# A change to a kernel

A Trainium2 kernel in Tile. Each change is traced through the code before it is run; then its result is given, and at the end why.

## The inputs

From the reference program:

~~~python
D_MODEL = 1024
BATCH = 1
SEQ = 512
DEPTH = 2
GRID_W = 64
CTX_LEN = 256
CHUNK = 128
A_GROUPS = 4
A_W = D_MODEL // 2
A_GROUP_DIM = A_W // A_GROUPS
B_HEAD_DIM = 64
B_W = D_MODEL // 2
B_HEADS = B_W // B_HEAD_DIM
WIN_H = 8
WIN_W = 16
MIX_IN = 2 * A_W + 3 * B_W
MIX_OUT = A_W + B_W
CONV_K = 31
CONV_W = D_MODEL
FFN = 4 * D_MODEL
N_EVEN = (DEPTH + 1) // 2
N_ODD = DEPTH // 2
EPS = 1e-6
NEG = -1e30
kernel_name = "hybrid_gmlp_natten_conformer_dit"
_drawn_inputs = setup_inputs
def setup_inputs(seed: int = 0) -> dict:
    key = jax.random.key(seed)
    ks = jax.random.split(key, 24)
    f32 = jnp.float32
    nrm = lambda k, shape, s: jax.random.normal(k, shape, f32) * s
    D = D_MODEL
    return {
        "x": nrm(ks[0], (BATCH, SEQ, D), 1.0),
        "c": nrm(ks[1], (BATCH, D), 1.0),
        "ctx": nrm(ks[2], (BATCH, CTX_LEN, D), 1.0),
        "c_ctx": nrm(ks[3], (D,), 1.0),
        "w_mod": nrm(ks[4], (DEPTH, D, 6 * D), 0.5 * D ** -0.5),
        "b_mod": nrm(ks[5], (DEPTH, 6 * D), 0.02),
        "norm_g": 1.0 + nrm(ks[6], (DEPTH, 2, D), 0.05),
        "w_in": nrm(ks[7], (N_EVEN, D, MIX_IN), D ** -0.5),
        "w_out": nrm(ks[8], (N_EVEN, MIX_OUT, D), MIX_OUT ** -0.5),
        "ln_v_g": 1.0 + nrm(ks[9], (N_EVEN, A_W), 0.05),
        "w_sp": nrm(ks[10], (N_EVEN, A_GROUPS, CHUNK, CHUNK), CHUNK ** -0.5),
        "b_sp": 1.0 + nrm(ks[11], (N_EVEN, A_GROUPS, CHUNK), 0.1),
        "rpb": nrm(ks[12], (N_EVEN, B_HEADS, 2 * WIN_H - 1, 2 * WIN_W - 1), 0.1),
        "w_pw1": nrm(ks[13], (N_ODD, D, 2 * CONV_W), D ** -0.5),
        "b_pw1": nrm(ks[14], (N_ODD, 2 * CONV_W), 0.02),
        "w_dw": nrm(ks[15], (N_ODD, CONV_K, CONV_W), CONV_K ** -0.5),
        "b_dw": nrm(ks[16], (N_ODD, CONV_W), 0.02),
        "ln_c_g": 1.0 + nrm(ks[17], (N_ODD, CONV_W), 0.05),
        "ln_c_b": nrm(ks[18], (N_ODD, CONV_W), 0.02),
        "w_pw2": nrm(ks[19], (N_ODD, CONV_W, D), CONV_W ** -0.5),
        "b_pw2": nrm(ks[20], (N_ODD, D), 0.02),
        "w_ff1": nrm(ks[21], (DEPTH, D, FFN), D ** -0.5),
        "w_ff2": nrm(ks[22], (DEPTH, FFN, D), FFN ** -0.5),
        "final_g": 1.0 + nrm(ks[23], (D,), 0.05),
    }
def setup_inputs(seed=0):
    import zlib
    import numpy as np
    out = dict(_drawn_inputs(seed))
    spreads = {}
    factors = {'ctx': 129.424,
     'ln_v_g': 7.194,
     'b_sp': 3.472,
     'rpb': 52.464,
     'b_pw1': 8.0,
     'b_dw': 8.0,
     'ln_c_g': 6.062,
     'ln_c_b': 28.23,
     'b_pw2': 8.0,
     'c_ctx': 8.0}
    for name, (base, spread) in spreads.items():
        noise = np.random.default_rng([zlib.crc32(name.encode()), seed]).standard_normal(out[name].shape)
        drawn = base * np.exp(spread * noise) if base else spread * noise
        out[name] = __import__('jax').numpy.asarray(drawn.astype(out[name].dtype))
    for name, factor in factors.items():
        out[name] = (out[name] * factor).astype(out[name].dtype)
    return out
~~~

## The kernel

This version passes the check below. Parts that the changes do not touch are left out, as marked.

~~~python
import math
from collections import deque
from contextlib import ExitStack
import numpy as np
import concourse.bass as bass
import concourse.tile as tile
from concourse import mybir
from concourse._compat import with_exitstack
F32 = mybir.dt.float32
F32R = mybir.dt.float32r
AF = mybir.ActivationFunctionType
ALU = mybir.AluOpType
AX = mybir.AxisListType
P = 128
D = 1024
KC = D // P
T = 512
TC = 256
H = T // 2
EPS = 1e-6
NEG = -1e30
CONV_K = 31
PAD = CONV_K // 2
VECTOR_CONV = (1, 2, 3)
V_BMOD = 0
V_NG = V_BMOD + 96
V_FG = V_NG + 32
V_LNV = V_FG + 8
V_BPW1 = V_LNV + 4
V_WDW = V_BPW1 + 16
V_BDW = V_WDW + 8 * CONV_K
V_LCG = V_BDW + 8
V_LCB = V_LCG + 8
V_BPW2 = V_LCB + 8
NV = V_BPW2 + 8
C_ID = 0
C_ANTI = C_ID + P
C_HEAD = C_ANTI + P
C_TAP = C_HEAD + 2
C_MASK = C_TAP + 32
NC_ = C_MASK + 3 * 256
KSTART = [0, 8, 24, 32]
KKIND = [0, 1, 1, 2]
SHIFT = [0, -8, -8, -16]
@with_exitstack
def body(ctx: ExitStack, tc: tile.TileContext, I: dict, out: bass.AP):
    nc = tc.nc
    act, dve, pool, pe, sync = nc.scalar, nc.vector, nc.gpsimd, nc.tensor, nc.sync
    ctx.enter_context(tc.manual_schedule())
    cp = ctx.enter_context(tc.tile_pool(name="consts", bufs=1))
    wp = ctx.enter_context(tc.tile_pool(name="weights", bufs=1))
    bp = ctx.enter_context(tc.tile_pool(name="blocks", bufs=1))
    pp = ctx.enter_context(tc.tile_pool(name="psum", bufs=8, space=bass.MemoryType.PSUM))
    uid = [0]
    def nm(s):
        uid[0] += 1
        return f"{s}_{uid[0]}"
    def bank():
        return pp.tile([P, 512], F32, tag="ps", name=nm("ps"))
    def blk(dt=F32, s="b"):
        return bp.tile([P, 512], dt, tag="blk", name=nm(s), bufs=18)
    def slot(dt=F32, cols=512, s="t"):
        return bp.tile([P, cols], dt, tag="tmp", name=nm(s), bufs=6)
    def small(cols=8, s="sm"):
        return bp.tile([P, cols], F32, tag="small", name=nm(s), bufs=24)
    FULL = [(0, T)]
    HALVES = [(0, H), (H, T)]
    def mm3(ps, w, a, first, last):
        pe.matmul(ps, w[0], a[0], start=first, stop=False)
        pe.matmul(ps, w[1], a[0], start=False, stop=False)
        pe.matmul(ps, w[0], a[1], start=False, stop=last)
    def split(hi, lo, src, e=None, el=None):
        (e or act.copy)(hi, src)
        (el or dve).tensor_tensor(lo, src, hi.bitcast(F32), op=ALU.subtract)
    class Pieces:
        def __init__(self, parts):
            self.parts = parts
        def __getitem__(self, at):
            _, k, c = at
            return self.parts[k // 2][:, k % 2, c]
    class Weights:
        def __init__(self, srcs):
            self.srcs = srcs
            self.raws, self.his, self.extra = {}, {}, {}
            self.loaded = self.cut = self.used = self.freed = 0
        def load(self):
            n = self.loaded
            if n >= len(self.srcs):
                return
            self.loaded += 1
            t = wp.tile([P, KC, 256], F32, tag="raw", name=nm("raw"), bufs=2)
            sync.dma_start(t, self.srcs[n].rearrange("p (k c) -> p k c", c=256))
            self.raws[n] = t
        def pieces(self, n=1, el=None):
            for _ in range(n):
                i, q = divmod(self.cut, 4)
                held = sum(t not in self.extra for t in range(self.freed, i))
                if i >= self.loaded or (held > 1 and i not in self.extra):
                    return
                if q == 0:
                    if i in self.extra:
                        parts = self.extra[i]()
                    else:
                        hl = [wp.tile([P, KC, 256], F32R, tag=t, name=nm(t), bufs=2) for t in ("whi", "wlo")]
                        parts = [[t[:, 2 * j : 2 * j + 2, :] for j in range(4)] for t in hl]
                    self.his[i] = tuple(Pieces(t) for t in parts)
                hi, lo = self.his[i]
                e = (dve, pool)[q % 2] if el == "both" else el
                split(hi.parts[q], lo.parts[q], self.raws[i][:, 2 * q : 2 * q + 2, :], el=e)
                self.cut += 1
                if q == 3:
                    del self.raws[i]
                    self.load()
        def use(self):
            i = self.used
            self.used += 1
            while self.cut < 4 * (i + 1):
                before = self.cut
                self.pieces()
                assert self.cut > before
            return self.his.pop(i)
        def free(self):
            self.freed += 1
    ff_srcs = []
    for l in range(2):
        s = [I["w_ff1"][l, i] for i in range(4)]
        for g in range(1, 4):
            f1 = [I["w_ff1"][l, 4 * g + i] for i in range(4)]
            f2 = [I["w_ff2"][l, g - 1, i] for i in range(4)]
            s += [f1[0]] + (f2 + f1[1:] if g < 3 else f2[:3] + f1[1:] + f2[3:])
        ff_srcs.append(s + [I["w_ff2"][l, 3, i] for i in range(4)])
    w_in = I["w_in"]
    W = Weights([w_in[i] for i in (4, 5, 8, 9, 6, 7, 2, 3, 0, 1)] + [I["w_out"][i] for i in range(4)]
                + ff_srcs[0] + [I["w_pw1"][i] for i in range(8)] + [I["w_pw2"][i] for i in range(4)]
                + ff_srcs[1])
    aux = deque()
    def work(us):
        while aux and us > 0:
            queue = aux[0]
            cost, go = queue.popleft()
            go()
            us -= cost
            if not queue:
                aux.popleft()
            elif len(aux) > 1:
                aux[0], aux[1] = aux[1], aux[0]
    def steps(m, w, c, acts, evac, t0=0, t1=T, ks=range(KC), every=2):
        ks = list(ks)
        ps = bank()[:, : t1 - t0]
        for n, k in enumerate(ks):
            mm3(ps, (w[0][:, k, c : c + P], w[1][:, k, c : c + P]),
                (acts[k][0][:, t0:t1], acts[k][1][:, t0:t1]), n == 0, n == len(ks) - 1)
            if n % every == every - 1 and n < len(ks) - 1:
                yield
        evac(m, ps, t0, t1)
        yield
    def run(gen):
        for _ in gen:
            pass
    def together(ms, acts, evac, t0=0, t1=T, ks=range(KC), hook=None):
        ks = list(ks)
        pss = [bank()[:, : t1 - t0] for _ in ms]
        for n, k in enumerate(ks):
            a = acts[k][0][:, t0:t1], acts[k][1][:, t0:t1]
            for (m, w, c), ps in zip(ms, pss):
                pe.matmul(ps, w[0][:, k, c : c + P], a[0], start=n == 0, stop=False)
                pe.matmul(ps, w[1][:, k, c : c + P], a[0], start=False, stop=False)
            for (m, w, c), ps in zip(ms, pss):
                pe.matmul(ps, w[0][:, k, c : c + P], a[1], start=False, stop=n == len(ks) - 1)
            if hook:
                hook(n)
        return [lambda m=m, ps=ps: evac(m, ps, t0, t1) for (m, w, c), ps in zip(ms, pss)]
    def chunk(m, w, c, acts, evac, us, ks=range(KC), t0=0, t1=T, np_=2, el=None):
        ks = list(ks)
        ps = bank()[:, : t1 - t0]
        for n, k in enumerate(ks):
            mm3(ps, (w[0][:, k, c : c + P], w[1][:, k, c : c + P]),
                (acts[k][0][:, t0:t1], acts[k][1][:, t0:t1]), n == 0, n == len(ks) - 1)
        W.pieces(np_, el)
        work(us)
        evac(m, ps, t0, t1)
    ma = ExitStack()
    mpa = ma.enter_context(tc.tile_pool(name="mixer_a", bufs=1))
    def aslot(dt=F32, s="a"):
        return mpa.tile([P, 512], dt, tag="ablk", name=nm(s), bufs=12)
    cc = slot(cols=KC * 32, s="cc").rearrange("p (k m) -> p k m", m=32)
    sync.dma_start(cc, I["cc"])
    x0 = []
    for k in range(KC):
        t = aslot(s="x0")
        x0.append(t)
        sync.dma_start(t, I["xT"][:, k, :])
    st = ExitStack()
    sp = st.enter_context(tc.tile_pool(name="start", bufs=1))
    wmA = []
    def graw():
        return wp.tile([P, 2048], F32, tag="graw", name=nm("graw"), bufs=1)
    def load_wmA(i):
        w = graw() if i == 0 else sp.tile([P, 2048], F32, name=f"wmA{i}")
        sync.dma_start(w, I["wmA"][i])
        wmA.append(w.rearrange("p (k n) -> p k n", k=2))
    vec = cp.tile([P, NV], F32, name="vec")
    sync.dma_start(vec, I["vec"])
    kon = cp.tile([P, NC_], F32, name="kon")
    sync.dma_start(kon[:, :C_MASK], I["kon"][:, :C_MASK])
    for i in range(4):
        load_wmA(i)
    W.load()
    W.load()
    for i in range(4, 8):
        load_wmA(i)
    sync.dma_start(kon[:, C_MASK:], I["kon"][:, C_MASK:])
    ctile = []
    for k in range(0, KC, 2):
        t = aslot(s="ctx")
        sync.dma_start(t.rearrange("p (a b) -> p a b", b=TC), I["ctxT"][:, k : k + 2, :])
        ctile += [t[:, :TC], t[:, TC:]]
    ident = kon[:, C_ID : C_ID + P]
    anti = kon[:, C_ANTI : C_ANTI + P]
    ones = cp.tile([P, P], F32, name="ones")
    pool.memset(ones, 1.0)
    epsc = cp.tile([P, 1], F32, name="epsc")
    pool.memset(epsc, EPS)
    expo = cp.tile([P, 2], F32, name="expo")
    pool.memset(expo, -0.5)
    eps4 = cp.tile([P, 1], F32, name="eps4")
    pool.memset(eps4, 4 * EPS)
    def vcol(base, i, n=1):
        return vec[:, base + i : base + i + n]
    def preload(func):
        act.activation(small(1, "pre"), epsc, func)
    mods = {}
    class SumSq:
        def __init__(self, e=None):
            self.acc = self.late = None
            self.e = e or dve
        def add(self, src, t0, t1):
            if self.acc is None:
                self.acc = blk(s="acc")
                self.done = 0
            if self.done < t1:
                assert self.done == t0
                self.done = t1
                act.activation(self.acc[:, t0:t1], src, AF.Square)
                return
            sq = slot(cols=t1 - t0, s="sq")
            act.activation(sq, src, AF.Square)
            self.flush()
            self.late = sq, t0, t1
        def flush(self):
            if self.late:
                sq, t0, t1 = self.late
                self.e.tensor_tensor(self.acc[:, t0:t1], self.acc[:, t0:t1], sq, op=ALU.add)
                self.late = None
        def total(self, t0, t1):
            self.flush()
            self.ps = bank()[:, : t1 - t0]
            pe.matmul(self.ps, ones, self.acc[:, t0:t1], start=True, stop=True)
        def rstd(self, t0, t1):
            r = slot(cols=t1 - t0, s="rstd")
            act.activation(r, self.ps, AF.Sqrt, bias=epsc, scale=1.0 / D)
            dve.reciprocal(r, r)
            return r
    def gain(norm, s):
        t = small(8, "gs")
        dve.scalar_tensor_tensor(t, s, 1.0, vcol(V_NG, norm * 8, 8), op0=ALU.add, op1=ALU.mult)
        return t
    def modulate(items, r, alt):
        low = None
        for k, (src, gs, sh, hi, lo) in enumerate(items):
            t = slot(cols=src.shape[-1], s="t")
            dve.scalar_tensor_tensor(t, src, gs, r, op0=ALU.mult, op1=ALU.mult)
            if alt(k):
                act.activation(t, t, AF.Identity, bias=sh)
                act.copy(hi, t)
            else:
                act.activation(hi, t, AF.Identity, bias=sh)
            if low:
                low()
            def low(t=t, sh=sh, hi=hi, lo=lo, k=k):
                if alt(k):
                    pool.tensor_tensor(lo, t, hi.bitcast(F32), op=ALU.subtract)
                else:
                    dve.scalar_tensor_tensor(lo, t, sh, hi.bitcast(F32), op0=ALU.add, op1=ALU.subtract)
            yield
        low()
        yield
    def pair(s="h"):
        return blk(F32R, s + "hi"), blk(F32R, s + "lo")
    sc = blk(s="sc")[:, : KC * 32].rearrange("p (k m) -> p k m", m=32)
    act.activation(sc, cc, AF.Silu)
    ss = SumSq()
    for k in range(KC):
        ss.add(x0[k], 0, T)
    ss.total(0, T)
    r0 = ss.rstd(0, T)
    modA, gsA = [], []
    pmod = {}
    def mod_products(f, k0, k1):
        if k0 == 0:
            pmod[f] = bank()[:, :256]
        for k in range(k0, k1):
            for g in range(4):
                pe.matmul(pmod[f][32 * g : 32 * g + 32, :], sc[:, k, :],
                          wmA[4 * f + k // 2][:, k % 2, g * 256 : (g + 1) * 256],
                          start=k == 0, stop=k == KC - 1)
    def mod_columns(f):
        pm = pmod[f]
        ms = slot(cols=256, s="ms")
        act.copy(ms, pm)
        pmt = bank()[:, :256]
        for j in range(2):
            pe.transpose(pmt[:, j * P : (j + 1) * P], ms[:, j * P : (j + 1) * P], ident)
        m = cp.tile([P, 2, 2, 4], F32, name=f"modA{f}")
        gs = cp.tile([P, 2, 4], F32, name=f"gsA{f}")
        bm = vcol(V_BMOD, 0, 16).rearrange("p (s f g j) -> p f s g j", s=2, f=2, g=2)[:, f]
        for v in range(2):
            dve.tensor_tensor(
                m[:, v].rearrange("p s (g j) -> p s g j", g=2),
                pmt.rearrange("p (j s g m) -> p m s g j", j=2, s=2, g=2)[:, v], bm, op=ALU.add)
            dve.scalar_tensor_tensor(gs[:, v, :], m[:, v, 1, :], 1.0, vcol(V_NG, 4 * f, 4),
                                     op0=ALU.add, op1=ALU.mult)
        modA.append(m)
        gsA.append(gs)
    def colA(v, k):
        f, j = divmod(k, 4)
        return gsA[f][:, v, j : j + 1], modA[f][:, v, 0, j : j + 1]
    h = [pair() for _ in range(KC)]
    q0 = [bank() for _ in range(4)]
    def first_products(k0, k1):
        for k in range(k0, k1):
            for n in range(4):
                w, c = wqk[n // 2], (n % 2) * P
                mm3(q0[n], (w[0][:, k, c : c + P], w[1][:, k, c : c + P]), h[k], k == 0, k == KC - 1)
    def first_operand(f):
        return modulate([(x0[k], *colA(0, k), h[k][0], h[k][1]) for k in range(4 * f, 4 * f + 4)], r0,
                        lambda k: False)
    mod_products(0, 0, 8)
    mod_columns(0)
    mod = first_operand(0)
    next(mod)
    W.pieces(1)
    next(mod)
    W.pieces(4)
    run(mod)
    W.pieces(3)
    wqk = {0: W.use(), 1: W.use()}
    first_products(0, 3)
    mod_products(1, 0, 6)
    first_products(3, 4)
    mod_products(1, 6, 8)
    cs = SumSq(pool)
    for k in range(KC):
        cs.add(ctile[k], 0, TC)
    mod_columns(1)
    mod = first_operand(1)
    next(mod)
    cB = cp.tile([P, D], F32, name="cB")
    for i in range(2):
        pb = bank()
        for k in range(4):
            dgc = slot(cols=P, s="dgc")
            pool.tensor_scalar(dgc, ident, sc[:, 4 * i + k, 0:1], None, op0=ALU.mult)
            pe.matmul(pb[:, k * P : (k + 1) * P], ones, dgc, start=True, stop=True)
        act.copy(cB[:, i * 512 : (i + 1) * 512], pb)
    run(mod)
    st.close()
    first_products(4, 5)
    cs.total(0, TC)
    rc = cs.rstd(0, TC)
    first_products(5, 8)
    gemv_srcs = [(0, 2), (0, 3), (0, 4), (0, 5)] + [(1, q) for q in range(6)]
    for l, q in gemv_srcs:
        mods[(l, q)] = cp.tile([P, 8], F32, name=f"mod{l}{q}")
    gemv_tile = {}
    gpool = [None, 1]
    gs_ = ExitStack()
    def gemv_load(i):
        if i < 40:
            if gpool[0] and i % 2:
                t = gpool[0].tile([P, 2048], F32, tag="graw2", name=nm("graw2"), bufs=1)
            else:
                t = graw()
            sync.dma_start(t, I["wmB"][i])
            gemv_tile[i] = t
    def gemv(j):
        i, e = divmod(j, 2)
        l, q = gemv_srcs[j // 8]
        wv = gemv_tile[i][:, e * D : (e + 1) * D]
        dve.tensor_tensor_reduce(
            out=wv, in0=wv, in1=cB, scale=1.0, scalar=vcol(V_BMOD, l * 48 + q * 8 + j % 8),
            op0=ALU.mult, op1=ALU.add, accum_out=mods[(l, q)][:, j % 8 : j % 8 + 1])
        if e:
            del gemv_tile[i]
            while gpool[1] < (i + 3 if gpool[0] else i + 2):
                gemv_load(gpool[1])
                gpool[1] += 1
    def queue_gemv(j0, j1):
        jobs = [(1.2, lambda j=j: gemv(j)) for j in range(j0, j1)]
        if aux:
            aux[0].extend(jobs)
        else:
            aux.append(deque(jobs))
    mix = ExitStack()
    mp = mix.enter_context(tc.tile_pool(name="mixer", bufs=1))
    def mslot(dt=F32, s="m"):
        return mp.tile([P, 512], dt, tag="mblk", name=nm(s), bufs=14)
    def perm(t):
        return t.rearrange("p (b r c) -> p r b c", b=8, r=8)
    def tok(t):
        return t.rearrange("p (r b c) -> p r b c", b=8, r=8)
    q_s, k_s, kc_s, v_s = {}, {}, {}, {}
    def evac_qk(m, ps, t0, t1):
        kind, p_ = m
        if kind == "q":
            for e in range(2):
                t = slot(s="qt")
                act.activation(perm(t), tok(ps), AF.Copy, scale=kon[:, C_HEAD + e : C_HEAD + e + 1])
                pr = (aslot(F32R, "qh"), aslot(F32R, "ql"))
                split(pr[0], pr[1], t, dve.tensor_copy)
                q_s[2 * p_ + e] = pr
        else:
            t = slot(s="kt")
            act.copy(perm(t), tok(ps))
            pr = (mslot(F32R, "kh"), mslot(F32R, "kl"))
            split(pr[0], pr[1], t, dve.tensor_copy)
            k_s[p_] = pr
    hc = []
    for k in range(KC):
        t = mslot(F32R, "hc")
        hc.append((t[:, :TC], t[:, TC:]))
    run(modulate([(ctile[k], *colA(1, k), hc[k][0], hc[k][1]) for k in range(KC)], rc, lambda k: k % 2 == 1))
    preload(AF.Exp)
    for n in range(4):
        evac_qk(("qk"[n % 2], n // 2), q0[n], 0, T)
    def ctx_k(p_, w, c):
        ps = bank()[:, :TC]
        for k in range(KC):
            mm3(ps, (w[0][:, k, c : c + P], w[1][:, k, c : c + P]), hc[k], k == 0, k == KC - 1)
            if k == 3:
                yield
        t = mslot(F32R, "kc")
        act.copy(t[:, :TC], ps)
        dve.tensor_tensor(t[:, TC:], ps, t[:, :TC].bitcast(F32), op=ALU.subtract)
        kc_s[p_] = (t[:, :TC], t[:, TC:])
        yield
    def turn_v(m, t):
        v = mp.tile([P, 7, P], F32, tag="vtok", name=nm("vtok"), bufs=2)
        pa, pb = bank(), bank()
        for i in range(4):
            pe.transpose(pa[:, i * P : (i + 1) * P], t[:, i * P : (i + 1) * P], ident)
        for i in range(3):
            pe.transpose(pb[:, i * P : (i + 1) * P], t[:, i * P + 64 : (i + 1) * P + 64], ident)
        act.copy(v[:, 0:4, :].rearrange("p a b -> p (a b)"), pa)
        act.copy(v[:, 4:7, :].rearrange("p a b -> p (a b)"), pb[:, : 3 * P])
        v_s[m] = v
    later = deque()
    def evac_v(m, ps, t0, t1):
        t = aslot(s="vt")
        act.copy(perm(t), tok(ps))
        later.append(lambda: turn_v(m, t))
    def do_later():
        while later:
            later.popleft()()
    vc = [mp.tile([P, 512], F32, tag="vc", name=f"vc{i}", bufs=2) for i in range(2)]
    def ctx_v(i, w, n):
        ps = bank()[:, :256]
        for k in range(KC):
            hh, hl = hc[k][0][:, n * P : (n + 1) * P], hc[k][1][:, n * P : (n + 1) * P]
            pe.matmul(ps, hh, w[0][:, k, :], start=k == 0, stop=False)
            pe.matmul(ps, hl, w[0][:, k, :], start=False, stop=False)
            pe.matmul(ps, hh, w[1][:, k, :], start=False, stop=k == KC - 1)
            if k == 3:
                yield
        act.copy(vc[n][:, i * 256 : (i + 1) * 256], ps)
        yield
    def values(i):
        w = W.use()
        for e in range(2):
            yield from steps(2 * i + e, w, e * P, h, evac_v)
        yield from ctx_v(i, w, 0)
        if i == 0:
            do_later()
        yield from ctx_v(i, w, 1)
        W.free()
    def project(p_):
        w = W.use()
        yield from steps(("q", p_), w, 0, h, evac_qk)
        yield from steps(("k", p_), w, P, h, evac_qk)
        yield from ctx_k(p_, w, P)
        W.free()
    biases = mp.tile([P, 13, 256], F32, name="biases")
    pool.memset(biases[:, 12, :], 0.0)
    def load_bias(hd):
        rev = mp.tile([P, 272], F32, tag="rev", name=nm("rev"), bufs=2)
        src = I["rpb"]
        for b in range(2):
            sync.dma_start(
                rev[64 * b : 64 * b + 64, :265],
                bass.AP(src.tensor, src.offset + hd * 465 + 8 * b, [[31, 8], [1, 8], [1, 265]]))
        return rev
    def head_bias(hd, rev):
        ps = bank()
        pe.matmul(ps[:, :265], anti, rev[:, :265], start=True, stop=True)
        bt = biases[:, 3 * (hd % 4) : 3 * (hd % 4) + 3, :]
        for kind, sh in enumerate((0, -8, -16)):
            for b in range(2):
                o = 16 + sh + 16 * b
                dve.tensor_tensor(
                    bt[:, kind, 128 * b : 128 * b + 128].rearrange("p (b r c) -> p b r c", r=8, c=8),
                    ps[:, o : o + 248].rearrange("p (r w) -> p r w", w=31)[:, :, :16].rearrange(
                        "p r (b c) -> p b r c", c=8),
                    kon[:, C_MASK + kind * 256 + 128 * b : C_MASK + kind * 256 + 128 * b + 128].rearrange(
                        "p (b r c) -> p b r c", r=8, c=8),
                    op=ALU.add)
    gmv = mp.tile([P, 4, 4, 2], F32, name="gmv")
    gn, u_s = {}, {}
    def gelu2(dst, ps, n):
        t = slot(cols=n, s="gelu")
        act.activation(t, ps, AF.Square, scale=math.sqrt(0.044715))
        dve.scalar_tensor_tensor(t, t, 1.0, ps, op0=ALU.add, op1=ALU.mult)
        act.activation(t, t, AF.Tanh, scale=math.sqrt(2.0 / math.pi))
        dve.scalar_tensor_tensor(dst, t, 1.0, ps, op0=ALU.add, op1=ALU.mult)
    def gate(i):
        w = W.use()
        for n in range(4):
            ps = bank()[:, :256]
            for k in range(KC):
                hh, hl = h[k][0][:, n * P : (n + 1) * P], h[k][1][:, n * P : (n + 1) * P]
                pe.matmul(ps, hh, w[0][:, k, :], start=k == 0, stop=False)
                pe.matmul(ps, hl, w[0][:, k, :], start=False, stop=False)
                pe.matmul(ps, hh, w[1][:, k, :], start=False, stop=k == KC - 1)
                if k == 3:
                    yield
            if i == 0:
                gn[n] = mslot(s="gn")
            gt = gn[n][:, i * 256 : (i + 1) * 256]
            gelu2(gt, ps, 256)
            for e in range(2):
                bs = small(6, "bs")
                dve.bn_stats(bs, gt[:, e * P : (e + 1) * P])
                dve.bn_aggr(gmv[:, n, 2 * i + e, :], bs)
            yield
        W.free()
    def gate_norm():
        sd = mp.tile([P, 16], F32, name="gsd")
        act.activation(sd, gmv[:, :, :, 1].rearrange("p a b -> p (a b)"), AF.Sqrt, bias=eps4)
        dve.reciprocal(sd, sd)
        for n in range(4):
            for g in range(4):
                dve.tensor_scalar(gn[n][:, g * P : (g + 1) * P], gn[n][:, g * P : (g + 1) * P],
                                  gmv[:, n, g, 0:1], sd[:, 4 * n + g : 4 * n + g + 1],
                                  op0=ALU.subtract, op1=ALU.mult)
    def evac_u(m, ps, t0, t1):
        u_s[m] = mslot(s="u")
        gelu2(u_s[m], ps, T)
    def content(i):
        w = W.use()
        for e in range(2):
            yield from steps(2 * i + e, w, e * P, h, evac_u)
        W.free()
    units = [(p_, j) for p_ in range(4) for j in range(4)]
    sm, pts, po, yb, tot = {}, {}, {}, {}, {}
    def scores(u):
        p_, j = units[u]
        b0 = KSTART[j] // 8
        if j == 0:
            tot[p_] = mp.tile([P, 8], F32, tag="tot", name=nm("tot"), bufs=2)
        kk = tuple(k_s[p_][i][:, b0 * 64 : b0 * 64 + 256] for i in range(2))
        pss = []
        for e in range(2):
            hd = 2 * p_ + e
            ps = bank()
            qh = tuple(q_s[hd][i][:, j * P : (j + 1) * P] for i in range(2))
            mm3(ps[:, :256], qh, kk, True, True)
            mm3(ps[:, 256:], qh, kc_s[p_], True, True)
            pss.append(ps)
        res = []
        for e in range(2):
            hd = 2 * p_ + e
            s = mp.tile([P, 512], F32, tag="s", name=nm("s"), bufs=4)
            t = small(4, "st")
            kind = 3 * (hd % 4) + KKIND[j]
            dve.tensor_tensor_reduce(
                out=s.rearrange("p (a b) -> p a b", b=256), in0=pss[e].rearrange("p (a b) -> p a b", b=256),
                in1=biases[:, kind : 13 : 12 - kind, :], scale=-1.0, scalar=3e38,
                op0=ALU.add, op1=ALU.min, accum_out=t[:, 0:1])
            act.activation(s, s, AF.Exp, bias=t[:, 0:1], scale=-1.0, accum_out=tot[p_][:, 4 * e + j : 4 * e + j + 1])
            res.append(s)
        sm[u] = res
    def turn(u):
        pts[u] = []
# ... lines 593 to 595 left out
        for e in range(2):
# ... lines 597 to 600 left out
            t = mp.tile([P, 512], F32, tag="pt", name=nm("pt"), bufs=2)
            (dve.tensor_copy if e else act.copy)(t, pt)
            pts[u].append(t)
        del sm[u]
    def weigh(u):
        p_, j = units[u]
        if j == 0:
            po[p_] = bank()
        b0 = KSTART[j] // 8
        i0 = b0 // 2 if b0 % 2 == 0 else 4 + b0 // 2
        for i in range(4):
            for e in range(2):
                hd = 2 * p_ + e
                lv = v_s[p_][:, i0 + i, e * 64 : e * 64 + 64] if i < 2 else vc[i - 2][:, hd * 64 : hd * 64 + 64]
                pe.matmul(po[p_][e * 64 : e * 64 + 64, j * P : (j + 1) * P], lv,
                          pts[u][e][:, i * P : (i + 1) * P], start=i == 0, stop=i == 3)
        del pts[u]
        if j == 3:
            pr = bank()
            for i in range(4):
                for e in range(2):
                    pe.matmul(pr[64 * e : 64 * e + 64, i * P : (i + 1) * P],
                              tot[p_][:, 4 * e + i : 4 * e + i + 1].to_broadcast([P, 64]), ident,
                              start=True, stop=True)
            rs = slot(s="rs")
            act.copy(rs, pr)
            b = aslot(s="yb")
            dve.tensor_tensor(tok(b), perm(po[p_]), perm(rs), op=ALU.mult)
            yb[p_] = b
    revs = {hd: load_bias(hd) for hd in range(2)}
    gemv_load(0)
    queue_gemv(0, 24)
    run(ctx_k(0, wqk[0], P))
    W.free()
    W.pieces(4)
    run(ctx_k(1, wqk[1], P))
    W.free()
    for n, _ in enumerate(values(0)):
        if n in (2, 4):
            head_bias(n // 2 - 1, revs.pop(n // 2 - 1))
        W.pieces(1)
        if n % 3 == 2:
            work(1)
    gate_in = {}
    def filling():
        yield from values(1)
        yield from project(2)
        yield from project(3)
        for name, s in (("bsp", I["b_sp"].partition_broadcast(P)), ("wsp", I["w_spT"])):
            gate_in[name] = mslot(s=name).rearrange("p (g q) -> p g q", q=P)
            sync.dma_start(gate_in[name], s)
        yield from gate(0)
        yield from gate(1)
        yield from content(0)
        yield from content(1)
    fill = filling()
    nfill = [0]
    def more(n):
        for _ in range(n):
            if next(fill, 1) is None:
                nfill[0] += 1
            W.pieces(1)
    NU = len(units)
    for u in range(NU):
        scores(u)
        more(1)
        if u >= 2:
            weigh(u - 2)
        more(1)
        p_, j = units[u]
        if u >= 1:
            turn(u - 1)
        if p_ < 3 and j in (0, 1):
            revs[2 * p_ + 2 + j] = load_bias(2 * p_ + 2 + j)
        if p_ < 3 and j in (1, 2):
            head_bias(2 * p_ + 1 + j, revs.pop(2 * p_ + 1 + j))
        more(1)
        work(1)
        if u in (7, 11):
            later.popleft()()
        if u >= 8:
            more(1)
    weigh(NU - 2)
    turn(NU - 1)
    more(2)
    weigh(NU - 1)
    gate_norm()
    more(100)
    y = {}
    for p_ in range(4):
        y[4 + p_] = pair(s="y")
        split(y[4 + p_][0], y[4 + p_][1], yb[p_])
    for g in range(4):
        ps = bank()
        for n in range(4):
            pe.matmul(ps[:, n * P : (n + 1) * P], gn[n][:, g * P : (g + 1) * P], gate_in["wsp"][:, g, :],
                      start=True, stop=True)
        s = slot(s="sg")
        dve.scalar_tensor_tensor(
            s.rearrange("p (n q) -> p n q", q=P), ps.rearrange("p (n q) -> p n q", q=P),
            vcol(V_LNV, g), gate_in["bsp"][:, g : g + 1, :].to_broadcast([P, 4, P]), op0=ALU.mult, op1=ALU.add)
        dve.scalar_tensor_tensor(s, s, 0.5, u_s[g], op0=ALU.mult, op1=ALU.mult)
        y[g] = pair(s="y")
        split(y[g][0], y[g][1], s)
    mix.close()
    ma.close()
    xp = ctx.enter_context(tc.tile_pool(name="stream", bufs=1))
    x = xp.tile([P, KC, T], F32, name="x")
    for i in range(2):
        sync.dma_start(x[:, 4 * i : 4 * i + 4, :], I["xT"][:, 4 * i : 4 * i + 4, :])
    def residual(gate, ss):
        def evac(m, ps, t0, t1):
            dve.scalar_tensor_tensor(x[:, m, t0:t1], ps, gate[:, m : m + 1], x[:, m, t0:t1],
                                     op0=ALU.mult, op1=ALU.add)
            if ss is not None:
                ss.add(x[:, m, t0:t1], t0, t1)
        return evac
    def norm_between(acts, evac, ss, norm, l, qs, qc, evac_next, ids, third, ks=range(KC),
                     between=lambda: None):
        (a0, a1), (b0, b1) = HALVES
        hs = [pair() for _ in range(KC)]
        W.extra[W.used + 2] = third
        w = W.use()
        for i in range(2):
            chunk(4 + i, w, i * P, acts, evac, 2, ks, np_=4, el="both")
        W.free()
        gs = gain(norm, mods[(l, qc)])
        sh = mods[(l, qs)]
        w = W.use()
        def halves(t0, t1, r):
            return modulate([(x[:, k, t0:t1], gs[:, k : k + 1], sh[:, k : k + 1],
                              hs[k][0][:, t0:t1], hs[k][1][:, t0:t1]) for k in range(KC)], r,
                            lambda k: k % 2 == 1)
        def go(gen, n=1):
            for _ in range(n):
                next(gen, None)
        chunk(6, w, 0, acts, evac, 0, ks, a0, a1, 3, "both")
        seven = together([(7, w, P)], acts, evac, a0, a1, ks)[0]
        seven()
        W.pieces(1, pool)
        box = {}
        def hook(n):
            if n == 4:
                ss.total(a0, a1)
                box["a"] = halves(a0, a1, ss.rstd(a0, a1))
        six = together([(6, w, 0)], acts, evac, b0, b1, ks, hook)[0]
        ma_ = box["a"]
        six()
        go(ma_, 2)
        seven = together([(7, w, P)], acts, evac, b0, b1, ks)[0]
        W.free()
        go(ma_, 2)
        seven()
        between()
        go(ma_)
        v0 = W.use()
        v1 = W.use()
        four = [(m, v, c) for m, v, c in zip(ids, (v0, v0, v1, v1), (0, P, 0, P))]
        def hook(n):
            if n == 2:
                ss.total(b0, b1)
                box["b"] = halves(b0, b1, ss.rstd(b0, b1))
            go(ma_)
            if n > 3:
                go(box["b"])
        ea = together(four, hs, evac_next, a0, a1, hook=hook)
        def hook(n):
            if n < 4:
                ea[n]()
            go(box["b"])
            if n > 3:
                W.pieces(1, "both")
        eb = together(four, hs, evac_next, b0, b1, hook=hook)
        W.free()
        W.free()
        for e in eb:
            e()
            W.pieces(1)
        return hs
    preload(AF.Sqrt)
    ss = SumSq()
    order = [4, 5, 6, 7, 0, 1, 2, 3]
    res = residual(mods[(0, 2)], ss)
    w0, w1 = W.use(), W.use()
    evs = together([(0, w0, 0), (1, w0, P), (2, w1, 0), (3, w1, P)], y, res, ks=order)
    W.free()
    W.free()
    for e in evs:
        e()
    def mlp(l, lead, us, tail):
        ff = ExitStack()
        if not l:
            gpool[0] = gs_.enter_context(tc.tile_pool(name="graw2", bufs=1))
        fp = ff.enter_context(tc.tile_pool(name=f"hidden{l}", bufs=1))
        ss = SumSq()
        hid = {}
        def evac1(m, ps, t0, t1):
            if m not in hid:
                hid[m] = tuple(fp.tile([P, T], F32R, tag="hid", name=nm("hid"), bufs=32) for _ in range(2))
            hi, lo = hid[m][0][:, t0:t1], hid[m][1][:, t0:t1]
            z = slot(cols=t1 - t0, s="z")
            act.activation(z, ps, AF.Relu)
            dve.tensor_tensor(z, z, z, op=ALU.mult)
            split(hi, lo, z)
        def third():
            ts = [[fp.tile([P, T], F32R, tag="hid", name=nm("w3"), bufs=32) for _ in range(2)] for _ in range(4)]
            return [[t[e].rearrange("p (k c) -> p k c", c=256) for t in ts] for e in range(2)]
        h = lead(evac1, [(0, i) for i in range(4)], third)
        def ff1(g, i):
            w = W.use()
            for e in range(2):
                chunk((g, 2 * i + e), w, e * P, h, evac1, us)
            W.free()
        def ff2(g, i):
            acts = [hid[(g, k)] for k in range(KC)]
            w = W.use()
            ev = residual(mods[(l, 5)], ss if g == 3 else None)
            for e in range(2):
                chunk(2 * i + e, w, e * P, acts, ev, us)
            W.free()
        ff1(0, 2)
        ff1(0, 3)
        for g in range(1, 4):
            ff1(g, 0)
            n2 = 4 if g < 3 else 3
            for i in range(n2):
                ff2(g - 1, i)
            for i in range(1, 4):
                ff1(g, i)
            for i in range(n2, 4):
                ff2(g - 1, i)
        for i in range(2):
            ff2(3, i)
        r = tail([hid[(3, k)] for k in range(KC)], residual(mods[(l, 5)], ss), ss, ff, third)
        return r
    queue_gemv(24, 80)
    TP = T + 2 * PAD + 1
    cv = {}
    def conv_begin():
        conv = ExitStack()
        vp = conv.enter_context(tc.tile_pool(name="conv", bufs=1))
        cv["stack"], cv["vp"] = conv, vp
        wq = vp.tile([P, KC, 32], F32, name="wq")
        sync.dma_start(wq, I["w_taps"])
        cv["wq"] = wq
        cv["matrices"] = {}
        cv["y"], cv["g"], cv["y4"] = {}, {}, {}
        preload(AF.Sigmoid)
    def evac_glu(m, ps, t0, t1):
# ... lines 850 to 856 left out
        if c not in cv["y"]:
            yt = vp.tile([P, TP], F32, tag="ypad", name=nm("ypad"), bufs=6)
            pool.memset(yt[:, :PAD], 0.0)
            pool.memset(yt[:, PAD + T :], 0.0)
            cv["y"][c] = yt
        yt = cv["y"][c]
        dve.scalar_tensor_tensor(yt[:, PAD + t0 : PAD + t1], ps, vcol(V_BPW1, c), cv["g"].pop((c, t0)),
                                 op0=ALU.add, op1=ALU.mult)
        if t1 < T:
            return
        z = vp.tile([P, T], F32, name=nm("zc"), tag="zc", bufs=8)
        zs[c] = z
        if c in VECTOR_CONV:
            def tap(k):
                if k == 0:
                    dve.tensor_scalar(z, yt[:, 0:T], vcol(V_WDW, c * CONV_K), vcol(V_BDW, c),
                                      op0=ALU.mult, op1=ALU.add)
                else:
                    dve.scalar_tensor_tensor(z, yt[:, k : k + T], vcol(V_WDW, c * CONV_K + k), z,
                                             op0=ALU.mult, op1=ALU.add)
            jobs = [(0.7, lambda k=k: tap(k)) for k in range(CONV_K)]
            aux.append(deque(jobs + [(1.8, lambda: take(c, dve))]))
        else:
            for g in range(4):
                y4 = vp.tile([P, T + 28], F32, tag="y4", name=nm("y4"), bufs=12)
                for u in range(4):
                    to, of = y4[32 * u : 32 * u + 32], yt[32 * g : 32 * g + 32, u : u + T + 28]
                    if c == 7 and g == 3:
                        act.copy(to, of)
                    else:
                        sync.dma_start(to, of)
                cv["y4"][c, g] = y4
    zs = {}
    def conv_weights(c):
        n = len(cv["matrices"]) % 2
        wd = cv["matrices"][c] = cv["wd"][:, n * 1024 : n * 1024 + 1024].rearrange("p (a b) -> p a b", b=32)
        pool.tensor_tensor(
            wd, kon[:, C_TAP : C_TAP + 32].unsqueeze(1).to_broadcast([P, 32, 32]),
            cv["wq"][:, c].unsqueeze(2).to_broadcast([P, 32, 32]), op=ALU.mult)
    def conv_steps(c, t0, t1):
        wd = cv["matrices"][c]
        ps = bank()[:, : t1 - t0]
        for k in range(8):
            if k == 3:
                yield
            for g in range(4):
                pe.matmul(ps[32 * g : 32 * g + 32, :], wd[:, g * 8 + k, :],
                          cv["y4"][c, g][:, 4 * k + t0 : 4 * k + t1], start=k == 0, stop=k == 7)
        act.activation(zs[c][:, t0:t1], ps, AF.Identity, bias=vcol(V_BDW, c))
        yield
    def conv_pe(c, t0=0, t1=T):
        run(conv_steps(c, t0, t1))
    def colsum(ps, t):
        pe.matmul(ps, ones, t, start=True, stop=True)
# ... lines 911 to 924 left out
    def conv_module(h):
        vp = cv["vp"]
        cv["sums", False] = tuple(vp.tile([P, T], F32, name=nm("lsum")) for _ in range(2))
# ... lines 928 to 930 left out
        def glu(c):
            w = W.use()
            chunk(("g", c), w, 0, h, evac_glu, 4.0, el=pool)
            chunk(("a", c), w, P, h, evac_glu, 4.0, el=pool)
            W.free()
# ... lines 936 to 940 left out
        def biased(ms):
            for m in ms:
                act.activation(x[:, m, :], x[:, m, :], AF.Identity, bias=bg[:, m : m + 1])
# ... lines 944 to 950 left out
        cv["m0"] = vp.tile([P, T], F32, name="m0")
# ... lines 952 to 977 left out
        def sums(t0, t1):
            ps = bank()[:, :4]
            for i in range(4):
                b = t0 + i % 2 * P
                pe.matmul(ps[:, i : i + 1], (lsum, lsq)[i // 2][:, b : b + P], ones[:, :1], start=True, stop=True)
            q = small(8, "q")
            dve.tensor_scalar(q[:, 0:4], ps, 1.0 / D, None, op0=ALU.mult)
            dve.tensor_tensor(q[:, 4:6], q[:, 0:2], q[:, 0:2], op=ALU.mult)
            dve.scalar_tensor_tensor(q[:, 4:6], q[:, 2:4], EPS, q[:, 4:6], op0=ALU.add, op1=ALU.subtract)
            pool.tensor_tensor(q[:, 2:4], q[:, 4:6], expo, op=ALU.pow)
            stat[t0] = q
        def stats(t0, t1):
            q = stat[t0]
            ps = bank()
            for i in range(4):
                pe.matmul(ps[:, i * P : (i + 1) * P], q[:, i : i + 1].to_broadcast([P, P]), ident,
                          start=True, stop=True)
            r = vp.tile([P, T], F32, tag="mur", name=nm("mur"), bufs=2)
            act.copy(r[:, :H], ps[:, :H])
            act.copy(r[:, H:], ps[:, H:])
            stat[t0] = r
# ... lines 999 to 1013 left out
        def go(gen, n=1):
            for _ in range(n):
                next(gen, None)
# ... lines 1017 to 1034 left out
        w0, w1 = W.use(), W.use()
        def hook(n):
            go(na)
            if n == 2:
                sums(b0, b1)
            if n == 4:
                stats(b0, b1)
                cv["nb"] = normed(b0, b1)
            if n > 4:
                go(cv["nb"])
# ... lines 1045 to 1061 left out
    def lead0(evac, ids, third):
        return norm_between(y, res, ss, 1, 0, 3, 4, evac, ids, third, order)
    def tail0(acts, ev, ss, ff, third):
        while aux:
            work(1)
        def free_gemv():
            ts = [wp.tile([P, 2048], F32R, tag="graw", name=nm("w3"), bufs=1),
                  gpool[0].tile([P, 2048], F32R, tag="graw2", name=nm("w3"), bufs=1)]
            return [[t[:, 512 * q : 512 * q + 512].rearrange("p (k c) -> p k c", c=256) for q in range(4)]
                    for t in ts]
        def between():
            ff.close()
            conv_begin()
# ... lines 1075 to 1078 left out
    def lead1(evac, ids, third):
        return norm_between(ch, ev, ssc, 3, 1, 3, 4, evac, ids, third)
    def tail1(acts, ev, ss, ff, third):
# ... lines 1082 to 1086 left out
        for t0, t1 in HALVES:
# ... lines 1088 to 1092 left out
            o = wp.tile([P, KC, H], F32, tag="raw", name=nm("o"), bufs=2)
# ... lines 1094 to 1099 left out
def _layout(inp):
    g = {k: np.asarray(v) for k, v in inp.items()}
    f = np.float32
    def cols(v):
        return v.reshape(-1, P).T
    def wt(w):
        k, n = w.shape
        return w.reshape(k // P, P, n // 256, 256).transpose(2, 1, 0, 3).reshape(n // 256, P, (k // P) * 256)
# ... lines 1108 to 1122 left out
    kon = np.zeros((P, NC_), f)
# ... lines 1124 to 1129 left out
        lo = c - 8
# ... lines 1131 to 1138 left out
    kon[:, C_TAP : C_TAP + 32] = np.tile(np.eye(32), (4, 1))
# ... lines 1140 to 1156 left out
def kernel(**inputs):
# ... lines 1158 to 1161 left out
    for name, a in _layout(inputs).items():
        arrays[f"in_{name}_dram"] = a
        args[name] = nc.dram_tensor(f"in_{name}_dram", a.shape, mybir.dt.from_np(a.dtype), kind="ExternalInput").ap()
    out = nc.dram_tensor("out_0_dram", (P, KC, T), F32, kind="ExternalOutput").ap()
# ... lines 1166 to 1171 left out
~~~

## The check

Each version is built for the chip and then run in the instruction-level simulator with its race detector on. The run must end, and the outputs must be finite and agree with the reference within bounds. A version can fail by a data race, a semaphore race, a deadlock, NaN or inf, wrong values, a read of memory that it has not written, or a refusal by the build. The simulator fills memory that was never written with NaN and refuses most reads of bytes that still belong to an earlier tile. Tile gives a tile its slot at its first write; tiles of one tag take their slots in the order in which the code first writes them, while other ready work may be reordered; a deadlock over slots is found when the kernel is built.

## Change 1, to the kernel above

~~~diff
--- before.py
+++ after.py
@@ -91,26 +91,28 @@
             t = wp.tile([P, KC, 256], F32, tag="raw", name=nm("raw"), bufs=2)
             sync.dma_start(t, self.srcs[n].rearrange("p (k c) -> p k c", c=256))
             self.raws[n] = t
+        def piece(self, i, q, el=None):
+            if q == 0:
+                if i in self.extra:
+                    parts = self.extra[i]()
+                else:
+                    hl = [wp.tile([P, KC, 256], F32R, tag=t, name=nm(t), bufs=2) for t in ("whi", "wlo")]
+                    parts = [[t[:, 2 * j : 2 * j + 2, :] for j in range(4)] for t in hl]
+                self.his[i] = tuple(Pieces(t) for t in parts)
+            hi, lo = self.his[i]
+            e = (dve, pool)[q % 2] if el == "both" else el
+            split(hi.parts[q], lo.parts[q], self.raws[i][:, 2 * q : 2 * q + 2, :], el=e)
+            self.cut += 1
+            if q == 3:
+                del self.raws[i]
+                self.load()
         def pieces(self, n=1, el=None):
             for _ in range(n):
                 i, q = divmod(self.cut, 4)
                 held = sum(t not in self.extra for t in range(self.freed, i))
                 if i >= self.loaded or (held > 1 and i not in self.extra):
                     return
-                if q == 0:
-                    if i in self.extra:
-                        parts = self.extra[i]()
-                    else:
-                        hl = [wp.tile([P, KC, 256], F32R, tag=t, name=nm(t), bufs=2) for t in ("whi", "wlo")]
-                        parts = [[t[:, 2 * j : 2 * j + 2, :] for j in range(4)] for t in hl]
-                    self.his[i] = tuple(Pieces(t) for t in parts)
-                hi, lo = self.his[i]
-                e = (dve, pool)[q % 2] if el == "both" else el
-                split(hi.parts[q], lo.parts[q], self.raws[i][:, 2 * q : 2 * q + 2, :], el=e)
-                self.cut += 1
-                if q == 3:
-                    del self.raws[i]
-                    self.load()
+                self.piece(i, q, el)
         def use(self):
             i = self.used
             self.used += 1
@@ -209,12 +211,12 @@
     W.load()
     for i in range(4, 8):
         load_wmA(i)
-    sync.dma_start(kon[:, C_MASK:], I["kon"][:, C_MASK:])
     ctile = []
     for k in range(0, KC, 2):
         t = aslot(s="ctx")
         sync.dma_start(t.rearrange("p (a b) -> p a b", b=TC), I["ctxT"][:, k : k + 2, :])
         ctile += [t[:, :TC], t[:, TC:]]
+    sync.dma_start(kon[:, C_MASK:], I["kon"][:, C_MASK:])
     ident = kon[:, C_ID : C_ID + P]
     anti = kon[:, C_ANTI : C_ANTI + P]
     ones = cp.tile([P, P], F32, name="ones")
@@ -335,26 +337,6 @@
     def first_operand(f):
         return modulate([(x0[k], *colA(0, k), h[k][0], h[k][1]) for k in range(4 * f, 4 * f + 4)], r0,
                         lambda k: False)
-    mod_products(0, 0, 8)
-    mod_columns(0)
-    mod = first_operand(0)
-    next(mod)
-    W.pieces(1)
-    next(mod)
-    W.pieces(4)
-    run(mod)
-    W.pieces(3)
-    wqk = {0: W.use(), 1: W.use()}
-    first_products(0, 3)
-    mod_products(1, 0, 6)
-    first_products(3, 4)
-    mod_products(1, 6, 8)
-    cs = SumSq(pool)
-    for k in range(KC):
-        cs.add(ctile[k], 0, TC)
-    mod_columns(1)
-    mod = first_operand(1)
-    next(mod)
     cB = cp.tile([P, D], F32, name="cB")
     for i in range(2):
         pb = bank()
@@ -363,7 +345,33 @@
             pool.tensor_scalar(dgc, ident, sc[:, 4 * i + k, 0:1], None, op0=ALU.mult)
             pe.matmul(pb[:, k * P : (k + 1) * P], ones, dgc, start=True, stop=True)
         act.copy(cB[:, i * 512 : (i + 1) * 512], pb)
+    mod_products(0, 0, 8)
+    mod_columns(0)
+    W.piece(0, 0, pool)
+    mod = first_operand(0)
+    next(mod)
+    W.piece(0, 1, pool)
+    W.piece(1, 0)
+    next(mod)
+    W.piece(1, 1)
+    next(mod)
+    W.piece(0, 2, pool)
+    W.piece(1, 2)
     run(mod)
+    W.piece(0, 3, pool)
+    W.piece(1, 3)
+    wqk = {0: W.use(), 1: W.use()}
+    first_products(0, 2)
+    mod_products(1, 0, 2)
+    first_products(2, 3)
+    mod_products(1, 2, 4)
+    first_products(3, 4)
+    mod_products(1, 4, 8)
+    mod_columns(1)
+    cs = SumSq(pool)
+    for k in range(KC):
+        cs.add(ctile[k], 0, TC)
+    run(first_operand(1))
     st.close()
     first_products(4, 5)
     cs.total(0, TC)
@@ -425,6 +433,13 @@
             pr = (mslot(F32R, "kh"), mslot(F32R, "kl"))
             split(pr[0], pr[1], t, dve.tensor_copy)
             k_s[p_] = pr
+    def first_v():
+        ts = [mp.tile([P, 512], F32R, tag="s", name=nm("w3"), bufs=4) for _ in range(4)]
+        lo = wp.tile([P, 2048], F32R, tag="graw", name=nm("w3"), bufs=1)
+        return [[t.rearrange("p (k c) -> p k c", c=256) for t in
+                 (ts if e == 0 else [lo[:, 512 * q : 512 * q + 512] for q in range(4)])] for e in range(2)]
+    W.extra[2] = first_v
+    W.pieces(4, pool)
     hc = []
     for k in range(KC):
         t = mslot(F32R, "hc")
@@ -479,10 +494,10 @@
         for e in range(2):
             yield from steps(2 * i + e, w, e * P, h, evac_v)
         yield from ctx_v(i, w, 0)
+        yield from ctx_v(i, w, 1)
+        W.free()
         if i == 0:
             do_later()
-        yield from ctx_v(i, w, 1)
-        W.free()
     def project(p_):
         w = W.use()
         yield from steps(("q", p_), w, 0, h, evac_qk)
@@ -628,19 +643,16 @@
             dve.tensor_tensor(tok(b), perm(po[p_]), perm(rs), op=ALU.mult)
             yb[p_] = b
     revs = {hd: load_bias(hd) for hd in range(2)}
-    gemv_load(0)
-    queue_gemv(0, 24)
     run(ctx_k(0, wqk[0], P))
     W.free()
-    W.pieces(4)
     run(ctx_k(1, wqk[1], P))
     W.free()
     for n, _ in enumerate(values(0)):
         if n in (2, 4):
             head_bias(n // 2 - 1, revs.pop(n // 2 - 1))
         W.pieces(1)
-        if n % 3 == 2:
-            work(1)
+    gemv_load(0)
+    queue_gemv(0, 24)
     gate_in = {}
     def filling():
         yield from values(1)
~~~

### Trace

1. The hunks, in order:
- `Weights.pieces` is split; the new `piece(i, q, el)` carries tags `whi`/`wlo`, `raw`, and `self.cut`.
- The DMA of `kon[:, C_MASK:]` moves behind the four `ctx` loads.
- The old start block leaves; the `cB` build (tag `tmp`, two banks) now stands before `mod_products(0, 0, 8)`.
- The new start cuts weights 0 and 1 interleaved, with some lows on `pool`; `mod_products(1, ..)` runs in three parts; the `cs` squares come after `mod_columns(1)`.
- `first_v` gives weight 2 four tiles of tag `s` and one `graw` tile; `W.pieces(4, pool)` follows.
- In `values`, `do_later()` moves behind the second `ctx_v` and `W.free()`.
- `gemv_load(0)` and `queue_gemv(0, 24)` move behind the `values(0)` loop. The `W.pieces(4)` between the two `ctx_k` runs and the `if n % 3 == 2: work(1)` are removed.

2. Are all eight quarters of weights 0 and 1 cut before use? The calls are (0,0), (0,1), (1,0), (1,1), (0,2), (1,2), (0,3), (1,3). Each pair appears once, so `cut` is 8. `his[0]` and `his[1]` are created at q = 0, taking two slots each of `whi` and `wlo`. At (0,3) `load()` brings raw 2, at (1,3) raw 3, each into the slot just finished; `loaded` is 4. `W.use()` twice finds `cut` 8 >= 8. The `pool` lows have SBUF operands only, legal for GpSimd. Closed.

3. Do the interleaved PE groups disturb each other? `pmod[1]` has its own bank, and its four groups write `pmod[f][32 * g : 32 * g + 32, :]`, one quadrant each. The Trainium skill (PSUM page) says a `first_mm` clears only the bank and quadrants it writes. `q0[0..3]` are four more banks. The k ranges 0-2, 2-4, 4-8 and 0-2, 2-3, 3-4, 4-5, 5-8 are complete. First writes of `ps` tiles: sum, pb, pb, pmod0, pmt0, q0 x4, pmod1, pmt1, cs. By pmod1 the first five are evacuated, so at most four q0 plus two or three live, of 8.

4. Is there a `blk` shortage? First writes: sc, ss.acc, h[0..3] (8), cs.acc, h[4..7] (8), 19 in all for 18 slots. `ss.acc` ends at `ss.total(0, T)`, which precedes them. `cB` needs `sc` and `ident`; `sc` is written by the Silu, `ident` by the first kon DMA. `tmp` holds `r0` for long, and `dgc`, `ms`, `t` cycle in the other five; each `t` is finished one item later by `low`. No cycle.

5. Who last used `graw` when `first_v` takes it? `wmA[0]`, read by `mod_products(0, ..)`, is already finished in code order. `first_v` asks for 2048 F32R columns, equal in bytes to the existing tile. Tag `s` is four [P,512] tiles, the size and bufs of `scores`. `parts[k // 2][:, k % 2, c]` fits the [P,2,256] views. `i in self.extra` lets the cut pass with held = 2. After it `cut` = 12 and `loaded` = 5. `gemv_load(0)` now comes after `values(0)`, the only user of weight 2, so the `graw` order w3 then gemv is acyclic; `scores(0)` takes `s` after that too.

6. Weights after that: `values(0)` yields 4 + 4 from `steps` and 2 + 2 from `ctx_v`, 12 in total. `W.pieces(1)` twelve times cuts weight 3 (held 0, since t = 2 is in `extra`) and weight 4 (held 1), then returns at weight 5 with held 2. Two `whi` slots are held; 0 and 1 were freed. `values(1)` uses 3, `project(2)` uses 4, and at the use of 5 `freed` is 5, so the assertion holds.

7. `do_later()` after the last yield: the `for` loop exhausts the generator, so both entries of `later` run before `scores(0)`. `weigh(0)` at u = 2 finds `v_s[0]`. The kon mask DMA still precedes `head_bias` in code and is a tracked write. Closed.

8. What did the removed `work(1)` calls do? Each `work(1)` takes one job of cost 1.2 from `aux`, since `us` then falls to -0.2. In `values(0)` it ran at n = 2, 5, 8, 11: four jobs. The unit loop runs `work(1)` for u = 0..15: sixteen jobs. Question: which reader depends on those counts?

9. `gemv(j)` writes `mods[(l, q)][:, j % 8 : j % 8 + 1]` with `gemv_srcs[j // 8]`. So j = 0..7 fill (0,2), 8..15 fill (0,3), 16..23 fill (0,4). `residual(mods[(0, 2)], ss)` needs j 0..7, covered by sixteen jobs.

10. `lead0` calls `norm_between(.., 1, 0, 3, 4, ..)`. There, two `chunk(4 + i, w, i * P, acts, evac, 2, ks, np_=4, el="both")` run, each calling `work(2)`: 2 to 0.8 to -0.4, two jobs. That is four jobs. Then at once `gs = gain(norm, mods[(l, qc)])` reads all eight columns of `mods[(0, 4)]`.

11. The count: formerly 4 + 16 + 4 = 24, exactly j = 0..23, the last being column 7 of (0,4). Now 0 + 16 + 4 = 20, so j = 0..19. Columns 4..7 of `mods[(0, 4)]` come from j = 20..23, which are still in the queue. `queue_gemv(24, 80)` only extends behind them. `more`, `gate_norm`, the `y` loop and `together` call no `work`. Parts of `turn` are left out; the former total meeting the requirement of 24 without them agrees with no jobs there, but the lines are unseen.

12. Can Tile mend the order? It tracks accesses in the order in which the code makes them; the reader is traced before the writer, so the gemv becomes a later write that waits for the read. `mods[(0, 4)]` is a `cp` tile with no other writer and no memset. `dve.scalar_tensor_tensor(t, s, 1.0, ...)` therefore reads bytes 16..31 of each partition never written.

13. `mods[(0, 3)]` used as `sh` is complete (j 8..15). The later `mods` of layer 1 are drained by `tail0`'s `while aux`, so they are unaffected.

14. Forecast: the start block, the new slots for weight 2 and the PSUM use close. The four dropped `work(1)` calls leave four modulation columns unwritten when `gain` reads them, on every schedule. The first failure should be the read of never-written memory.

Verdict before the run: it reads memory that it has not written, or goes out of bounds (chance of passing: 4 in 100).

### Result

The version read memory that it had not written, or went out of bounds.

~~~text
RuntimeError: Attempt to read data for sbuf tensor mod04_484 (id: 101) accessed memory that's partially uninitialized
~~~

## Trying a fix

Step 11 found it: `mod04_484` is `mods[(0, 4)]`, read by `gain` after 20 of 24 jobs. The repair must supply four jobs earlier; the unit loop restores 20 before `queue_gemv(24, 80)` while `graw` stays with weight 2 through `values(0)`.

~~~diff
--- before.py
+++ after.py
@@ -688,5 +688,5 @@
             head_bias(2 * p_ + 1 + j, revs.pop(2 * p_ + 1 + j))
         more(1)
-        work(1)
+        work(2 if u % 4 == 3 else 1)
         if u in (7, 11):
             later.popleft()()
~~~

At u = 3, 7, 11 and 15, `work(2)` takes two jobs of cost 1.2, so the loop runs 20 jobs; the two chunks before `gain` run four more, ending at j = 23. Each second job still loads the next `graw` tile after its last reader. No tile or bank is added. The remaining risk is a fault in the reordered start or in `first_v` that the first read hid, since the left-out lines of `turn` are unchanged. Chance of passing: 88 in 100.

The patched version passed the check.

The pass confirms that 24 jobs before `gain` are enough; the patched version was not run on a chip. The patch cures the fault: the missing columns are now written before they are read, and the later start of the gemv jobs stays. It gives up the unit loop's even one job per unit and leaves no spare job. `work(4)` right after that loop would by count supply the same four.

## Why change 1 failed

The rule that decides the case is that most reads, `gain`'s read here included, need earlier writes of all their bytes, and that a job popped after the read in code order cannot serve it. It comes from the message and the code. Before the change these lines were protected only by an exact count of jobs, with none to spare.

A chip would be harmed: by the code, `gain` would compute from whatever those columns held.

The trace in hindsight. Steps 8 to 11 decided it, and they hold; step 12 correctly adds that Tile cannot move the later write ahead of the read. Step 11 leaned on `turn`, partly left out, for having no `work` call; the message fits that count, and so does the pass of the patched version. The patched version keeps the edits of steps 4 to 7 and passed, which supports them for the check only. The trace named no second fault, and the run of the patched version showed none.

To carry over. When a change removes or moves calls that drain a queue of deferred jobs, count the jobs run before each consumer of their results, and compare that with the last job index the consumer needs.
